# A change to a kernel

A Trainium2 kernel in Tile. Each change is traced through the code before it is run; then its result is given, and at the end why.

## The inputs

From the reference program:

~~~python
D_MODEL = 1024
BATCH = 1
SEQ = 1024
DEPTH = 2
N_MIXERS = 2
N_CONV_LAYERS = (DEPTH + 1) // 2
N_ATTN_LAYERS = DEPTH // 2
WIDTH = D_MODEL
N_PROJ = 4
CONV_K = 3
N_DIFF_HEADS = 8
HEAD_DIM = 64
V_DIM = 2 * HEAD_DIM
N_MAPS = 2 * N_DIFF_HEADS
NUM_BUCKETS = 32
MAX_EXACT = NUM_BUCKETS // 2
REL_MAX_DIST = 128
Q_BLOCK = 128
RMS_EPS = 1e-6
kernel_name = "hybrid_shortconv_diffattn_trunk"
_drawn_inputs = setup_inputs
def setup_inputs(seed: int = 0) -> dict:
    key = jax.random.key(seed)
    ks = jax.random.split(key, 13)
    f32 = jnp.float32
    x = jax.random.normal(ks[0], (BATCH, SEQ, D_MODEL), f32)
    norm_g = 1.0 + 0.02 * jax.random.normal(ks[1], (DEPTH, D_MODEL), f32)
    w_in = jax.random.normal(ks[2], (DEPTH, D_MODEL, N_PROJ * WIDTH), f32) * D_MODEL ** -0.5
    w_out = jax.random.normal(ks[3], (DEPTH, WIDTH, D_MODEL), f32) * WIDTH ** -0.5
    conv_w = jax.random.normal(ks[4], (N_CONV_LAYERS, WIDTH, CONV_K), f32) * CONV_K ** -0.5
    lambda_q1 = 0.1 * jax.random.normal(ks[5], (N_ATTN_LAYERS, HEAD_DIM), f32)
    lambda_k1 = 0.1 * jax.random.normal(ks[6], (N_ATTN_LAYERS, HEAD_DIM), f32)
    lambda_q2 = 0.1 * jax.random.normal(ks[7], (N_ATTN_LAYERS, HEAD_DIM), f32)
    lambda_k2 = 0.1 * jax.random.normal(ks[8], (N_ATTN_LAYERS, HEAD_DIM), f32)
    subln_g = 1.0 + 0.02 * jax.random.normal(ks[9], (N_ATTN_LAYERS, V_DIM), f32)
    rel_bias = 0.5 * jax.random.normal(ks[10], (NUM_BUCKETS, N_MAPS), f32)
    final_g = 1.0 + 0.02 * jax.random.normal(ks[11], (D_MODEL,), f32)
    return {"x": x, "norm_g": norm_g, "w_in": w_in, "w_out": w_out, "conv_w": conv_w,
            "lambda_q1": lambda_q1, "lambda_k1": lambda_k1, "lambda_q2": lambda_q2,
            "lambda_k2": lambda_k2, "subln_g": subln_g, "rel_bias": rel_bias,
            "final_g": final_g}
def setup_inputs(seed=0):
    import zlib
    import numpy as np
    out = dict(_drawn_inputs(seed))
    spreads = {}
    factors = {'lambda_q1': 64.0,
     'lambda_q2': 3.051,
     'lambda_k2': 4.731,
     'subln_g': 21.768,
     'final_g': 8.003}
    for name, (base, spread) in spreads.items():
        noise = np.random.default_rng([zlib.crc32(name.encode()), seed]).standard_normal(out[name].shape)
        drawn = base * np.exp(spread * noise) if base else spread * noise
        out[name] = __import__('jax').numpy.asarray(drawn.astype(out[name].dtype))
    for name, factor in factors.items():
        out[name] = (out[name] * factor).astype(out[name].dtype)
    return out
~~~

## The kernel

This version passes the check below.

~~~python
import math
from contextlib import ExitStack
import numpy as np
import concourse.bass as bass
import concourse.tile as tile
from concourse import mybir
from concourse._compat import with_exitstack
from concourse.masks import make_identity
F32 = mybir.dt.float32
F32R = mybir.dt.float32r
F16 = mybir.dt.float16
AF = mybir.ActivationFunctionType
ALU = mybir.AluOpType
AX = mybir.AxisListType.X
PSUM = bass.MemoryType.PSUM
DRAM = bass.MemoryType.DRAM
P = 128
D = 1024
S = 1024
KC = D // P
NH = 8
HD = 64
NMAPS = 16
NBUCK = 32
EPS = 1e-6
LAM_INIT = 0.8 - 0.6 * math.exp(-0.3)
MASK = -3.0e38
STRIP = 384
class Ring:
    def __init__(self, pool, tags):
        self.pool, self.tags, self.n = pool, tags, 0
    def tile(self, shape, dtype, name):
        tag = self.tags[self.n % len(self.tags)]
        self.n += 1
        return self.pool.tile(shape, dtype, tag=tag, name=name)
@with_exitstack
def trunk(ctx: ExitStack, tc: tile.TileContext, a: dict, out: bass.AP):
    nc = tc.nc
    V, A, G, T = nc.vector, nc.scalar, nc.gpsimd, nc.tensor
    dma = nc.sync.dma_start
    def f(t):
        return t.bitcast(F32)
    const = ctx.enter_context(tc.tile_pool(name="const", bufs=1))
    xp = ctx.enter_context(tc.tile_pool(name="xp", bufs=KC))
    wp = ctx.enter_context(tc.tile_pool(name="wp", bufs=1))
    sl = ctx.enter_context(tc.tile_pool(name="sl", bufs=1))
    sm = ctx.enter_context(tc.tile_pool(name="sm", bufs=1))
    dram = ctx.enter_context(tc.tile_pool(name="dram", bufs=1, space=DRAM))
    psm = ctx.enter_context(tc.tile_pool(name="psm", bufs=2, space=PSUM))
    pss = ctx.enter_context(tc.tile_pool(name="pss", bufs=2, space=PSUM))
    psa = ctx.enter_context(tc.tile_pool(name="psa", bufs=2, space=PSUM))
    WARM = 10
    def ring(name, n):
        return Ring(sl, [f"{name}{i}" for i in range(n)])
    r_k, r_q, r_v, r_v1, r_z = ring("k", 4), ring("q", 5), ring("v", 4), ring("u", 2), ring("z", 2)
    r_p1, r_p2, r_at = ring("pa", 2), ring("pb", 2), ring("at", 4)
    y_tags = r_k.tags + r_q.tags + r_v.tags + r_v1.tags + r_at.tags[:1]
    free = r_z.tags + r_p1.tags + r_p2.tags + r_at.tags[1:]
    g_sb = const.tile([P, 2, KC], F32, name="g_sb")
    dma(out=g_sb, in_=a["norm_g"])
    ident = const.tile([P, P], F32, name="ident")
    ident16 = const.tile([P, P], F16, name="ident16")
    ones_r = const.tile([P, P], F32R, name="ones_r")
    ones = f(ones_r)
    neghalf = const.tile([P, KC], F32, name="neghalf")
    cw = const.tile([P, KC, 3], F32, name="cw")
    fg = const.tile([P, KC], F32, name="fg")
    gsub = const.tile([P, 1], F32, name="gsub")
    rcol = const.tile([P, KC], F32, name="rcol")
    r_bc = const.tile([P, S], F32, name="r_bc")
    def constants():
        make_identity(nc, ident)
        V.tensor_copy(out=ident16, in_=ident)
        V.memset(neghalf, 1.0)
        V.tensor_copy(out=ones_r, in_=neghalf[:, 0:1].to_broadcast([P, P]))
        V.memset(neghalf, -0.5)
        dma(out=cw, in_=a["conv_w"])
        V.tensor_scalar(out=cw, in0=cw, scalar1=0.5, scalar2=None, op0=ALU.mult)
        dma(out=fg, in_=a["final_g"])
        dma(out=gsub, in_=a["subln_g"])
        V.tensor_scalar(out=gsub, in0=gsub, scalar1=0.5 * (1.0 - LAM_INIT), scalar2=None, op0=ALU.mult)
    zero = sl.tile([P, 512], F16, tag=free[0], name="zero")
    V.memset(zero, 0.0)
    warm = psa.tile([P, 512], F32, tag="av", name="warm")
    for i in range(WARM):
        T.matmul(warm, lhsT=zero[:, :P], rhs=zero, start=True, stop=True)
    def unit(src, dst=None, raw=None, lo=None):
        wr = wp.tile([P, D], F32, tag="wr", bufs=1, name="wr") if raw is None else raw
        dma(out=wr, in_=src)
        wh, wl = dst or [wp.tile([P, D], F32R, tag=t, bufs=2, name=t) for t in ("wh", "wl")]
        with tc.high_priority():
            A.activation(out=wh, in_=wr, func=AF.Copy)
            (lo or G).tensor_tensor(out=wl, in0=wr, in1=f(wh), op=ALU.subtract)
        return wh, wl
    def mm3(ps, wh, wl, rh, rl, ranges, ks=range(KC)):
        for k in ks:
            s = slice(k * P, (k + 1) * P)
            for w, r in ((wh, rh), (wh, rl), (wl, rh)):
                for o, t, n in ranges:
                    T.matmul(ps[:, o:o + n], lhsT=w[:, s], rhs=r[k][:, t:t + n],
                             start=(k == 0 and r is rh and w is wh), stop=(k == KC - 1 and w is wl))
    HALF = (slice(0, 512), slice(512, 1024))
    FULL = ((0, 0, 512), (512, 512, 512))
    def new_x():
        xh = [xp.tile([P, S], F32R, tag="xh", name=f"xh{k}") for k in range(KC)]
        xl = [xp.tile([P, S], F32R, tag="xl", name=f"xl{k}") for k in range(KC)]
        return xh, xl
    def norm_cols(sqs, n, rdst):
        cps = psa.tile([P, 512], F32, tag="av", name="cps")
        for b in range(n):
            for i, sq in enumerate(sqs):
                T.matmul(cps[:, b:b + 1], lhsT=sq[:, b * P:(b + 1) * P], rhs=ones[:, 0:1],
                         start=(i == 0), stop=(i == len(sqs) - 1))
        ms = const.tile([P, KC], F32, tag="ms", bufs=1, name="ms")
        V.tensor_scalar(out=ms[:, :n], in0=cps[:, :n], scalar1=1.0 / D, scalar2=EPS, op0=ALU.mult, op1=ALU.add)
        G.tensor_tensor(out=rdst, in0=ms[:, :n], in1=neghalf[:, :n], op=ALU.pow)
    def norm_rows(rsrc, dst, n, tag):
        for b0 in range(0, n, 4):
            nb = min(4, n - b0)
            dg = sl.tile([P, nb, P], F32, tag=tag, name="dg")
            V.tensor_tensor(out=dg, in0=ident.unsqueeze(1).to_broadcast([P, nb, P]),
                            in1=rsrc[:, b0:b0 + nb].unsqueeze(2).to_broadcast([P, nb, P]), op=ALU.mult)
            bps = psa.tile([P, 512], F32, tag="av", name="bps")
            T.matmul(bps[:, :nb * P], lhsT=ones, rhs=dg.rearrange("p a b -> p (a b)"), start=True, stop=True)
            A.activation(out=dst[:, b0 * P:(b0 + nb) * P], in_=bps[:, :nb * P], func=AF.Copy)
        return bps
    x2d = dram.tile([KC, P, S], F32, name="x2d")
    yd = dram.tile([NH, 2, P, 512], F32, name="yd")
    stripd = dram.tile([NMAPS, STRIP], F32, name="stripd")
    t_r2, t_acc, t_sq, t_v, t_xr, t_t = free[0], free[1], free[2], free[3], free[4:6], free[6:8]
    r_xr, r_t = Ring(sl, t_xr), Ring(sl, t_t)
    xh, xl = new_x()
    w3 = [(sl.tile([P, D], F32R, tag=y_tags[7 + 3 * u], name="w3h"),
           sl.tile([P, D], F32R, tag=y_tags[8 + 3 * u], name="w3l"),
           sl.tile([P, D], F32, tag=y_tags[9 + 3 * u], name="w3r")) for u in range(3)]
    ps3 = [[(pss.tile([P, 1024], F32, tag="sc", name="big"), FULL)],
           [(pss.tile([P, 1024], F32, tag="sc", name="big"), FULL)],
           [(psm.tile([P, 512], F32, tag="mm", name="mm"), ((0, 0, 512),)),
            (psm.tile([P, 512], F32, tag="mm", name="mm"), ((0, 512, 512),))]]
    acc = sl.tile([P, S], F32, tag=t_acc, name="acc")
    xrs = {}
    def pieces(k):
        return HALF if k == 0 else (slice(0, S),)
    def load_x(k):
        xrs[k] = r_xr.tile([P, S], F32, name="xr")
        for s in pieces(k):
            dma(out=xrs[k][:, s], in_=a["xT"][k][:, s])
    def split_x(k):
        xr = xrs.pop(k)
        for s in pieces(k):
            V.tensor_scalar(out=xh[k][:, s], in0=xr[:, s], scalar1=g_sb[:, 0, k:k + 1], scalar2=None, op0=ALU.mult)
            V.scalar_tensor_tensor(out=xl[k][:, s], in0=xr[:, s], scalar=g_sb[:, 0, k:k + 1], in1=f(xh[k])[:, s],
                                   op0=ALU.mult, op1=ALU.subtract)
        if k == 0:
            A.activation(out=acc, in_=xr, func=AF.Square)
            return
        sq = sl.tile([P, S], F32, tag=t_sq, name="sq")
        A.activation(out=sq, in_=xr, func=AF.Square)
        G.tensor_tensor(out=acc, in0=acc, in1=sq, op=ALU.add)
    for k2 in range(0, KC, 2):
        s2 = slice(k2 * P, (k2 + 2) * P)
        for u, (wh, wl, wr) in enumerate(w3):
            dma(out=wr[:, s2], in_=a["w_in0"][u][:, s2])
            if u == 0:
                load_x(k2)
        load_x(k2 + 1)
        for u, (wh, wl, wr) in enumerate(w3):
            A.activation(out=wh[:, s2], in_=wr[:, s2], func=AF.Copy)
            G.tensor_tensor(out=wl[:, s2], in0=wr[:, s2], in1=f(wh)[:, s2], op=ALU.subtract)
        for k in (k2, k2 + 1):
            split_x(k)
            for (wh, wl, _), pts in zip(w3, ps3):
                for pt, rng in pts:
                    mm3(pt, wh, wl, xh, xl, rng, ks=(k,))
        if k2 == 0:
            constants()
    norm_cols([acc], KC, rcol)
    norm_rows(rcol, r_bc, KC, t_acc)
    r2 = sl.tile([P, S], F32, tag=t_r2, name="r2")
    V.tensor_tensor(out=r2, in0=r_bc, in1=r_bc, op=ALU.mult)
    yh = [sl.tile([P, S], F32R, tag=y_tags[2 * k], name=f"yh{k}") for k in range(KC)]
    yl = [sl.tile([P, S], F32R, tag=y_tags[2 * k + 1], name=f"yl{k}") for k in range(KC)]
    for c in range(KC):
        ps = {}
        for gi, gname in enumerate("cuzb"):
            if c == 0 and gi < 3:
                ps[gname] = [pt[:, o:o + 512] for pt, rng in ps3[gi] for o, _, _ in rng]
            else:
                wh, wl = unit(a["w_in0"][4 * c + gi])
                pt = pss.tile([P, 1024], F32, tag="sc", name="big")
                mm3(pt, wh, wl, xh, xl, FULL)
                ps[gname] = [pt[:, s] for s in HALF]
            if gname == "c":
                crs = []
                for i, s in enumerate(HALF):
                    cr = sm.tile([P, 512], F32, tag="hi", bufs=2, name="cr")
                    if c == 0:
                        A.activation(out=cr, in_=ps["c"][i], func=AF.Copy)
                    else:
                        V.tensor_tensor(out=cr, in0=ps["c"][i], in1=r2[:, s], op=ALU.mult)
                    crs.append(cr)
            elif gname == "u":
                v = sl.tile([P, S], F32, tag=t_v, name="v")
                for i, s in enumerate(HALF):
                    V.tensor_tensor(out=v[:, s], in0=ps["u"][i], in1=crs[i], op=ALU.mult)
                if c == 0:
                    V.tensor_tensor(out=v, in0=v, in1=r2, op=ALU.mult)
                t = r_t.tile([P, S], F32, name="t")
                G.tensor_scalar(out=t, in0=v, scalar1=cw[:, c, 2:3], scalar2=0.0, op0=ALU.mult, op1=ALU.add)
                for j in (1, 2):
                    V.scalar_tensor_tensor(out=t[:, j:], in0=v[:, :S - j], scalar=cw[:, c, 2 - j:3 - j],
                                           in1=t[:, j:], op0=ALU.mult, op1=ALU.add)
            elif gname == "z":
                zs = []
                for i, s in enumerate(HALF):
                    zr = sm.tile([P, 512], F32, tag="lo", bufs=2, name="zr")
                    V.tensor_tensor(out=zr, in0=ps["z"][i], in1=r_bc[:, s], op=ALU.mult)
                    th = sm.tile([P, 512], F32, tag=("dgh", "dgl")[i], name="th")
                    A.activation(out=th, in_=zr, func=AF.Tanh, scale=0.5)
                    V.scalar_tensor_tensor(out=th, in0=th, scalar=1.0, in1=zr, op0=ALU.add, op1=ALU.mult)
                    G.tensor_tensor(out=th, in0=th, in1=r_bc[:, s], op=ALU.mult)
                    zs.append(th)
                for i, s in enumerate(HALF):
                    G.tensor_tensor(out=t[:, s], in0=t[:, s], in1=zs[i], op=ALU.mult)
            else:
                for i, s in enumerate(HALF):
                    V.tensor_tensor(out=t[:, s], in0=ps["b"][i], in1=t[:, s], op=ALU.mult)
                A.activation(out=yh[c], in_=t, func=AF.Copy)
                V.tensor_tensor(out=yl[c], in0=t, in1=f(yh[c]), op=ALU.subtract)
    rb = sl.tile([NBUCK, NMAPS], F32, tag=t_r2, name="rb")
    dma(out=rb, in_=a["rel_bias"])
    oh = sl.tile([NBUCK, 256], F32, tag=t_sq, name="oh")
    dma(out=oh, in_=a["onehot"])
    bias_ps = psa.tile([P, 512], F32, tag="av", name="bias_ps")
    T.matmul(bias_ps[:NMAPS, :256], lhsT=rb, rhs=oh, start=True, stop=True)
    strip = sl.tile([NMAPS, STRIP], F32, tag=t_v, name="strip")
    V.memset(strip[:, :P - 1], MASK)
    V.tensor_copy(out=strip[:, P - 1:P + 255], in_=bias_ps[:NMAPS, :256])
    V.memset(strip[:, P + 255:], 0.0)
    dma(out=stripd, in_=strip)
    lq = sl.tile([P, 4, HD], F32, tag=t_r2, name="lq")
    dma(out=lq, in_=a["lam"].unsqueeze(0).partition_broadcast(P))
    lp = sl.tile([P, 2, HD], F32, tag=t_v, name="lp")
    V.tensor_tensor(out=lp, in0=lq[:, 0:4:2, :], in1=lq[:, 1:4:2, :], op=ALU.mult)
    ls = const.tile([P, 2], F32, name="ls")
    V.reduce_sum(out=ls, in_=lp, axis=AX)
    le = const.tile([P, 2], F32, name="le")
    A.activation(out=le, in_=ls, func=AF.Exp)
    lam = const.tile([P, 1], F32, name="lam")
    V.tensor_tensor(out=lam, in0=le[:, 0:1], in1=le[:, 1:2], op=ALU.subtract)
    V.tensor_scalar(out=lam, in0=lam, scalar1=LAM_INIT, scalar2=None, op0=ALU.add)
    lab = const.tile([P, 1], F32, name="lab")
    V.scalar_tensor_tensor(out=lab, in0=lam, scalar=-1.0, in1=lam, op0=ALU.mult, op1=ALU.max)
    V.tensor_scalar(out=lab, in0=lab, scalar1=1.0, scalar2=None, op0=ALU.add)
    V.reciprocal(out=lab, in_=lab)
    cc = const.tile([P, 1], F32, name="cc")
    V.tensor_scalar(out=cc, in0=lab, scalar1=2.0 ** 14, scalar2=None, op0=ALU.mult)
    nlam = const.tile([P, 1], F32, name="nlam")
    V.tensor_scalar(out=nlam, in0=lam, scalar1=-1.0, scalar2=None, op0=ALU.mult)
    ec2 = const.tile([P, 1], F32, name="ec2")
    V.tensor_scalar(out=ec2, in0=cc, scalar1=cc, scalar2=EPS, op0=ALU.mult, op1=ALU.mult)
    V.tensor_scalar(out=ec2, in0=ec2, scalar1=1e-37, scalar2=None, op0=ALU.max)
    xh, xl = new_x()
    acc = sl.tile([P, S], F32, tag=t_acc, name="acc")
    for d in range(KC):
        wh, wl = unit(a["w_out0"][d])
        xr = r_xr.tile([P, S], F32, name="xr")
        dma(out=xr, in_=a["xT"][d])
        pt = pss.tile([P, 1024], F32, tag="sc", name="big")
        mm3(pt, wh, wl, yh, yl, FULL)
        x2 = r_t.tile([P, S], F32, name="x2")
        V.tensor_tensor(out=x2, in0=pt, in1=xr, op=ALU.add)
        A.activation(out=xh[d], in_=x2, func=AF.Copy, scale=g_sb[:, 1, d:d + 1])
        V.scalar_tensor_tensor(out=xl[d], in0=x2, scalar=g_sb[:, 1, d:d + 1], in1=f(xh[d]),
                               op0=ALU.mult, op1=ALU.subtract)
        dma(out=x2d[d], in_=x2)
        if d == 0:
            A.activation(out=acc, in_=x2, func=AF.Square)
        else:
            sq = sl.tile([P, S], F32, tag=t_sq, name="sq")
            A.activation(out=sq, in_=x2, func=AF.Square)
            if d < KC - 1:
                G.tensor_tensor(out=acc, in0=acc, in1=sq, op=ALU.add)
    norm_cols([acc, sq], KC, rcol)
    norm_rows(rcol, r_bc, KC, t_acc)
    heads = [dict() for _ in range(NH)]
    def proj(src, halves=(0, 1)):
        wh, wl = unit(src)
        for half in halves:
            s = HALF[half]
            pt = psm.tile([P, 512], F32, tag="mm", name="mm")
            mm3(pt, wh, wl, xh, xl, ((0, s.start, 512),))
            yield half, s, pt
    def proj_z(h, keep=None):
        for half, s, pt in proj(a["w_in1"][2 * NH + h]):
            with tc.high_priority():
                zr = sm.tile([P, 512], F32, tag="tq", name="zr")
                V.tensor_tensor(out=zr, in0=pt, in1=r_bc[:, s], op=ALU.mult)
            th = sm.tile([P, 512], F32, tag="hi", bufs=2, name="th") if keep is None else keep[:, s]
            A.activation(out=th, in_=zr, func=AF.Tanh, scale=0.5)
            V.scalar_tensor_tensor(out=th, in0=th, scalar=1.0, in1=zr, op0=ALU.add, op1=ALU.mult)
            if keep is None:
                o = heads[h]["o"]
                G.tensor_tensor(out=o[:, s], in0=o[:, s], in1=th, op=ALU.mult)
                dma(out=yd[h, half], in_=o[:, s])
    def proj_qk(h, kind):
        if kind == "k":
            kt = heads[h]["k"] = [r_k.tile([P, S], F32R, name="kt") for m in range(2)]
        else:
            heads[h]["q"] = {}
        for half, s, pt in proj(a["w_in1"][(NH if kind == "k" else 0) + h], dict.fromkeys(g // 2 for g in order(h))):
            with tc.high_priority():
                tq = sm.tile([P, 512], F32, tag="tq", name="tq")
                if kind == "k":
                    V.scalar_tensor_tensor(out=tq, in0=pt, scalar=HD ** -0.5, in1=r_bc[:, s],
                                           op0=ALU.mult, op1=ALU.mult)
                else:
                    V.tensor_tensor(out=tq, in0=pt, in1=r_bc[:, s], op=ALU.mult)
                hi = sm.tile([P, 512], F32R, tag="hi", bufs=2, name="hi")
                lo = sm.tile([P, 512], F32R, tag="lo", bufs=2, name="lo")
                A.activation(out=hi, in_=tq, func=AF.Copy)
                G.tensor_tensor(out=lo, in0=tq, in1=f(hi), op=ALU.subtract)
            if kind == "k":
                for m in range(2):
                    ms = slice(m * HD, (m + 1) * HD)
                    dma(out=f(kt[m])[0:HD, s], in_=f(hi)[ms])
                    dma(out=f(kt[m])[HD:P, s], in_=f(lo)[ms])
                continue
            for g in (g for g in order(h) if g // 2 == half):
                qt = r_q.tile([P, 2, 2, 256], F32R, name="qt")
                heads[h]["q"][g] = qt
                ts = slice((g % 2) * 256, (g % 2 + 1) * 256)
                for m in range(2):
                    ms = slice(m * HD, (m + 1) * HD)
                    dma(out=f(qt)[0:HD, m, 0, :], in_=f(hi)[ms, ts])
                    dma(out=f(qt)[HD:P, m, 0, :], in_=f(lo)[ms, ts])
                    dma(out=f(qt)[0:HD, m, 1, :], in_=f(lo)[ms, ts])
                    dma(out=f(qt)[HD:P, m, 1, :], in_=f(hi)[ms, ts])
    def proj_v(j):
        vt = heads[2 * j]["v"] = heads[2 * j + 1]["v"] = []
        ws = [unit(a["w_v"][j, i]) for i in range(2)]
        for tp in range(KC // 2):
            if tp % 2 == 0:
                ring = r_v1 if tp else r_v
                vt.append([ring.tile([P, 4, 256], F32R, name="vt") for part in range(2)])
            vh, vl = (t[:, 2 * (tp % 2):2 * (tp % 2) + 2, :] for t in vt[tp // 2])
            pt = psm.tile([P, 2, 256], F32, tag="mm", name="mm")
            for i in range(2):
                ts = slice((2 * tp + i) * P, (2 * tp + i + 1) * P)
                for k in range(KC):
                    wh, wl = ws[k // 4]
                    kk = slice((k % 4) * 256, (k % 4 + 1) * 256)
                    T.matmul(pt[:, i, :], lhsT=xh[k][:, ts], rhs=wh[:, kk], start=(k == 0), stop=False)
                    T.matmul(pt[:, i, :], lhsT=xh[k][:, ts], rhs=wl[:, kk], start=False, stop=False)
                    T.matmul(pt[:, i, :], lhsT=xl[k][:, ts], rhs=wh[:, kk], start=False, stop=(k == KC - 1))
            with tc.high_priority():
                tv = sm.tile([P, 2, 256], F32, tag="tq", name="tv")
                V.tensor_tensor(out=tv, in0=pt, in1=rcol[:, 2 * tp:2 * tp + 2].unsqueeze(2).to_broadcast([P, 2, 256]),
                                op=ALU.mult)
                A.activation(out=vh, in_=tv, func=AF.Copy)
                G.tensor_tensor(out=vl, in0=tv, in1=f(vh), op=ALU.subtract)
    def scores(h, g, qi):
        hd = heads[h]
        qb = 2 * g + qi
        L = (qb + 1) * P
        n = 768 if qb == 4 else max(256, L)
        st = sm.tile([P, 2], F32, tag="st", bufs=4, name="st")
        p1_ = r_p1.tile([P, S], F32, name="p1")
        p2_ = r_p2.tile([P, S], F32, name="p2")
        for m, pm in enumerate((p1_, p2_)):
            sc = pss.tile([P, 1024], F32, tag="sc", name="sc")
            qt = hd["q"][g]
            kt = hd["k"][m]
            for c0 in range(0, n, 512):
                c1_ = min(n, c0 + 512)
                for var in range(2):
                    T.matmul(sc[:, c0:c1_], lhsT=qt[:, m, var, qi * P:(qi + 1) * P], rhs=kt[:, c0:c1_],
                             start=(var == 0), stop=(var == 1))
            near = slice(max(0, L - 256), L)
            nw = min(256, L)
            V.tensor_tensor(out=sc[:, near], in0=sc[:, near], in1=hd["bias"][m][:, nw - 1::-1], op=ALU.add)
            nm = sm.tile([P, 1], F32, tag="nm", bufs=4, name="nm")
            V.tensor_reduce(out=nm, in_=sc[:, :L], axis=AX, op=ALU.max, negate=True)
            A.activation(out=pm[:, :L], in_=sc[:, :L], func=AF.Exp, bias=nm, accum_out=st[:, m:m + 1])
        cs = sm.tile([P, 2], F32, tag="cs", bufs=2, name="cs")
        V.reciprocal(out=cs, in_=st)
        V.tensor_scalar(out=cs[:, 1:2], in0=cs[:, 1:2], scalar1=st[:, 0:1], scalar2=nlam, op0=ALU.mult, op1=ALU.mult)
        V.tensor_scalar(out=cs[:, 0:1], in0=cs[:, 0:1], scalar1=cc, scalar2=None, op0=ALU.mult)
        V.scalar_tensor_tensor(out=p1_[:, :L], in0=p2_[:, :L], scalar=cs[:, 1:2], in1=p1_[:, :L],
                               op0=ALU.mult, op1=ALU.add)
        p16 = p2_.bitcast(F16)
        ah, al = p16[:, :S], p16[:, S:]
        A.activation(out=ah[:, :L], in_=p1_[:, :L], func=AF.Copy, scale=cs[:, 0:1])
        V.scalar_tensor_tensor(out=al[:, :L], in0=p1_[:, :L], scalar=cs[:, 0:1], in1=ah[:, :L],
                               op0=ALU.mult, op1=ALU.subtract)
        hd["a", qb] = (ah, al)
    def transposes(h, g, qi, kg):
        hd = heads[h]
        qb = 2 * g + qi
        if qi == 0 and kg == 0:
            hd["at", g] = [[r_at.tile([P, 4, 256], F32R, name="at") for i in range(2)]
                           for _ in range(g // 2 + 1)]
        ats = hd["at", g]
        q0 = qi * P
        nb = min(4, qb + 1 - 4 * kg)
        tp = psa.tile([P, 2, 512], F16, tag="av", name="tr")
        for i, src in enumerate(hd["a", qb]):
            for b in range(nb):
                kb = 4 * kg + b
                T.transpose(tp[:, i, b * P:(b + 1) * P], in_=src[:, kb * P:(kb + 1) * P],
                            identity=ident16)
        for i in range(2):
            dst = ats[kg][i][:, 0:nb, q0:q0 + P]
            srcv = tp[:, i, :nb * P].rearrange("p (b q) -> p b q", q=P)
            with tc.high_priority():
                if (qb + kg + i) % 3 == 0:
                    V.tensor_copy(out=dst, in_=srcv)
                else:
                    A.activation(out=dst, in_=srcv, func=AF.Copy)
        kb = qb + 1
        if qi == 0 and kb // 4 == kg:
            for i in range(2):
                G.memset(f(ats[kg][i])[:, kb % 4, 0:P], 0.0)
    def values(h, g):
        hd = heads[h]
        es = slice((h % 2) * P, (h % 2 + 1) * P)
        ats = hd["at", g]
        av = psa.tile([P, 512], F32, tag="av", name="av")
        nk = 2 * g + 2
        for kb in range(nk):
            th, tl = (t[:, kb % 4, :] for t in ats[kb // 4])
            vh, vl = (t[:, kb % 4, es] for t in hd["v"][kb // 4])
            T.matmul(av[:, :256], lhsT=vh, rhs=th, start=(kb == 0), stop=False)
            T.matmul(av[:, :256], lhsT=vh, rhs=tl, start=False, stop=False)
            T.matmul(av[:, :256], lhsT=vl, rhs=th, start=False, stop=(kb == nk - 1))
        if "o" not in hd:
            hd["o"] = r_z.tile([P, S], F32, name="o")
        with tc.high_priority():
            A.activation(out=hd["o"][:, g * 256:(g + 1) * 256], in_=av[:, :256], func=AF.Copy)
    def head_norm(h, half):
        o = heads[h]["o"][:, HALF[half]]
        sq = sm.tile([P, 512], F32, tag="dgh", name="sqo")
        A.activation(out=sq, in_=o, func=AF.Square)
        cps = psa.tile([P, 512], F32, tag="av", name="ops")
        for i in range(4):
            T.matmul(cps[:, i:i + 1], lhsT=sq[:, i * P:(i + 1) * P], rhs=ones[:, 0:1], start=True, stop=True)
        rr = sm.tile([P, 4], F32, tag="rr", bufs=2, name="rr")
        V.tensor_scalar(out=rr, in0=cps[:, 0:4], scalar1=1.0 / P, scalar2=ec2, op0=ALU.mult, op1=ALU.add)
        G.tensor_tensor(out=rr, in0=rr, in1=neghalf[:, 0:4], op=ALU.pow)
        rh = sm.tile([P, 4], F32R, tag="rh", bufs=2, name="rh")
        G.tensor_copy(out=rh, in_=rr)
        G.tensor_tensor(out=rr, in0=rr, in1=f(rh), op=ALU.subtract)
        dgs = []
        for src, tag in ((f(rh), "dgh"), (rr, "dgl")):
            dg = sm.tile([P, 4, P], F32R, tag=tag, name="dg")
            G.tensor_tensor(out=dg, in0=ident.unsqueeze(1).to_broadcast([P, 4, P]),
                            in1=src.unsqueeze(2).to_broadcast([P, 4, P]), op=ALU.mult)
            dgs.append(dg.rearrange("p a b -> p (a b)"))
        yield
        bps = psa.tile([P, 512], F32, tag="av", name="ops")
        for i, dg in enumerate(dgs):
            T.matmul(bps, lhsT=ones_r, rhs=dg, start=(i == 0), stop=(i == 1))
        V.scalar_tensor_tensor(out=o, in0=bps, scalar=gsub, in1=o, op0=ALU.mult, op1=ALU.mult)
        yield
    norms = []
    def attention(h):
        heads[h]["bias"] = [sm.tile([P, 256], F32, tag="bias", bufs=3, name="bias") for m in range(2)]
        for m, bias in enumerate(heads[h]["bias"]):
            src = stripd[2 * h + m:2 * h + m + 1, :]
            dma(out=bias, in_=bass.AP(src.tensor, src.offset, [[1, P], [1, 256]]))
        for i, g in enumerate(order(h)):
            for qi in range(2):
                scores(h, g, qi)
                for kg in range(g // 2 + 1):
                    transposes(h, g, qi, kg)
            if i % 2 == 0 and norms:
                next(norms.pop())
            values(h, g)
            if i % 2:
                norms.append(head_norm(h, g // 2))
                next(norms[-1])
    AHEAD = 4000
    def order(h):
        return (3, 2, 1, 0) if h in DESC else (0, 1, 2, 3)
    DESC = (1, 3, 5)
    proj_qk(0, "k")
    proj_qk(0, "q")
    proj_v(0)
    for h in range(NH):
        with tc.high_priority(offset=AHEAD):
            attention(h)
        if h + 1 < NH:
            proj_qk(h + 1, "k")
            proj_qk(h + 1, "q")
        if h > 0:
            proj_z(h - 1)
        if h % 2 and h + 1 < NH:
            proj_v((h + 1) // 2)
    L7 = NH - 1
    next(norms.pop())
    sz7 = r_k.tile([P, S], F32, name="sz7")
    proj_z(L7, sz7)
    o7 = heads[L7]["o"]
    yh, yl = new_x()
    r_yr = Ring(sl, [r_k.tags[1], r_q.tags[r_q.n % 5]])
    def split_y(h, half, yr):
        s = HALF[half]
        A.activation(out=yh[h][:, s], in_=yr, func=AF.Copy)
        G.tensor_tensor(out=yl[h][:, s], in0=yr, in1=f(yh[h])[:, s], op=ALU.subtract)
    def fetch_y(half, r_yr):
        s = HALF[half]
        for h in range(L7):
            if h % 2 == 0:
                yr2 = r_yr.tile([P, 2, 512], F32, name="yr")
            dma(out=yr2[:, h % 2, :], in_=yd[h, half])
            split_y(h, half, yr2[:, h % 2, :])
        G.tensor_tensor(out=o7[:, s], in0=o7[:, s], in1=sz7[:, s], op=ALU.mult)
        split_y(L7, half, o7[:, s])
    def out_part(t0, n, x3s):
        ts = slice(t0, t0 + n)
        acc = sm.tile([P, n], F32, tag="tq", name="acc") if n == 512 else sm.tile([P, n], F32, tag="bias", bufs=3, name="acc")
        for d in range(KC):
            wh, wl = out_unit(d)
            xr = sm.tile([P, n], F32, tag="hi", bufs=2, name="xr")
            dma(out=xr, in_=x2d[d][:, ts])
            pt = psm.tile([P, 512], F32, tag="mm", name="mm")
            mm3(pt, wh, wl, yh, yl, ((0, t0, n),))
            with tc.high_priority():
                V.tensor_tensor(out=x3s[d], in0=pt[:, :n], in1=xr, op=ALU.add)
            if d == 0:
                A.activation(out=acc, in_=x3s[d], func=AF.Square)
            else:
                sq = sm.tile([P, n], F32, tag="dgh", name="sq")
                A.activation(out=sq, in_=x3s[d], func=AF.Square)
                if d < KC - 1:
                    G.tensor_tensor(out=acc, in0=acc, in1=sq, op=ALU.add)
            A.activation(out=x3s[d], in_=x3s[d], func=AF.Copy, scale=fg[:, d:d + 1])
        return acc, sq
    def finish(t0, n, x3s, accs):
        nb = n // P
        rc = const.tile([P, 4], F32, tag="rc", bufs=2, name="rc")
        norm_cols(accs, nb, rc[:, :nb])
        rps = norm_rows(rc, r_bc[:, t0:t0 + n], nb, r_p1.tags[0])
        for d in range(KC):
            if t0 + n == S and d % 3 < 2:
                V.tensor_tensor(out=x3s[d], in0=x3s[d], in1=rps[:, :n], op=ALU.mult)
            else:
                G.tensor_tensor(out=x3s[d], in0=x3s[d], in1=r_bc[:, t0:t0 + n], op=ALU.mult)
            dma(out=out[d][:, t0:t0 + n], in_=x3s[d])
    def x3_tiles(tags, n):
        x3s = []
        for tag in tags:
            x3 = sl.tile([P, 1024 // n, n], F32, tag=tag, name="x3")
            x3s += [x3[:, i, :] for i in range(1024 // n)]
        return x3s
    fetch_y(0, r_yr)
    q7 = [r_q.tags[(r_q.n + 1 + i) % 5] for i in range(4)]
    wtags = [None] * 4 + q7 + r_k.tags[2:] + r_at.tags + r_p2.tags
    wo = []
    def out_unit(d):
        if d == len(wo):
            dst = None if d < 2 else [sl.tile([P, D], F32R, tag=t, name="wo") for t in wtags[2 * d:2 * d + 2]]
            raw = r_yr.tile([P, D], F32, name="wr") if d % 2 else None
            wo.append(unit(a["w_out1"][d], dst, raw, G))
        return wo[d]
    x3a = x3_tiles(r_v.tags[:2] + r_z.tags[:1], 512)
    x3a += [sm.tile([P, 512], F32, tag="lo", bufs=2, name="x3") for _ in range(2)]
    accs = out_part(0, 512, x3a)
    fetch_y(1, r_yr)
    finish(0, 512, x3a, accs)
    for t0, tags in ((512, r_v.tags[2:]), (768, r_v1.tags)):
        x3b = x3_tiles(tags, 256)
        finish(t0, 256, x3b, out_part(t0, 256, x3b))
def _onehot():
    d = np.arange(256)
    large = 16 + (np.log(np.maximum(d, 1).astype(np.float32) / np.float32(16))
                  / np.float32(math.log(8.0)) * np.float32(16)).astype(np.int32)
    b = np.where(d < 16, d, np.minimum(large, NBUCK - 1))
    m = np.zeros((NBUCK, 256), np.float32)
    m[b, np.arange(256)] += 1.0
    m[NBUCK - 1] -= 1.0
    return m
def _layout(i):
    c = np.ascontiguousarray
    w_in, w_out = np.asarray(i["w_in"]), np.asarray(i["w_out"])
    w0 = w_in[0].reshape(KC, P, 4, KC, P)[:, :, [1, 2, 3, 0]]
    w1 = w_in[1].reshape(KC, P, 4, KC, P)
    ar = {
        "xT": c(np.asarray(i["x"])[0].T).reshape(KC, P, S),
        "w_in0": c(w0.transpose(3, 2, 1, 0, 4)).reshape(32, P, D),
        "w_in1": c(w1[:, :, [0, 1, 3]].transpose(2, 3, 1, 0, 4)).reshape(24, P, D),
        "w_v": c(w_in[1][:, 2 * D:3 * D].reshape(2, 4, P, 4, 256).transpose(3, 0, 2, 1, 4)).reshape(4, 2, P, D),
        "w_out0": c(w_out[0].reshape(KC, P, KC, P).transpose(2, 1, 0, 3)).reshape(KC, P, D),
        "w_out1": c(w_out[1].reshape(KC, P, KC, P).transpose(2, 1, 0, 3)).reshape(KC, P, D),
        "norm_g": c(np.asarray(i["norm_g"]).reshape(2, KC, P).transpose(2, 0, 1)),
        "final_g": c(np.asarray(i["final_g"]).reshape(KC, P).T),
        "conv_w": c(np.asarray(i["conv_w"])[0].reshape(KC, P, 3).transpose(1, 0, 2)),
        "subln_g": c(np.asarray(i["subln_g"])[0].reshape(P, 1)),
        "rel_bias": c(np.asarray(i["rel_bias"])),
        "lam": c(np.stack([np.asarray(i[n])[0] for n in ("lambda_q1", "lambda_k1", "lambda_q2", "lambda_k2")])),
        "onehot": _onehot(),
    }
    return ar
def kernel(**inputs):
    import concourse.bacc as bacc
    from concourse.bass_utils import run_bass_kernel_spmd as run
    nc = bacc.Bacc("TRN2", target_bir_lowering=False, num_devices=1)
    arrays, aps = {}, {}
    for name, arr in _layout(inputs).items():
        arrays[f"in_{name}"] = arr
        aps[name] = nc.dram_tensor(f"in_{name}", arr.shape, mybir.dt.from_np(arr.dtype), kind="ExternalInput").ap()
    out = nc.dram_tensor("out_T", (KC, P, S), F32, kind="ExternalOutput").ap()
    with tile.TileContext(nc, schedule_with_timeline_sim=True) as tc:
        trunk(tc, aps, out)
    r = run(nc, [arrays], core_ids=[0])
    got = np.asarray(r.results[0]["out_T"]).reshape(D, S)
    return np.ascontiguousarray(got.T).reshape(1, S, D)
~~~

## The check

Each version is built for the chip and then run in the instruction-level simulator with its race detector on. The run must end, and the outputs must be finite and agree with the reference within bounds. A version can fail by a data race, a semaphore race, a deadlock, NaN or inf, wrong values, a read of memory that it has not written, or a refusal by the build. The simulator fills memory that was never written with NaN and refuses most reads of bytes that still belong to an earlier tile. Tile gives a tile its slot at its first write; tiles of one tag take their slots in the order in which the code first writes them, while other ready work may be reordered; a deadlock over slots is found when the kernel is built.

## Change 1, to the kernel above

~~~diff
--- before.py
+++ after.py
@@ -9,6 +9,7 @@
 F32 = mybir.dt.float32
 F32R = mybir.dt.float32r
 F16 = mybir.dt.float16
+I32 = mybir.dt.int32
 AF = mybir.ActivationFunctionType
 ALU = mybir.AluOpType
 AX = mybir.AxisListType.X
@@ -52,14 +53,13 @@
     WARM = 10
     def ring(name, n):
         return Ring(sl, [f"{name}{i}" for i in range(n)])
-    r_k, r_q, r_v, r_v1, r_z = ring("k", 4), ring("q", 5), ring("v", 4), ring("u", 2), ring("z", 2)
-    r_p1, r_p2, r_at = ring("pa", 2), ring("pb", 2), ring("at", 4)
-    y_tags = r_k.tags + r_q.tags + r_v.tags + r_v1.tags + r_at.tags[:1]
-    free = r_z.tags + r_p1.tags + r_p2.tags + r_at.tags[1:]
+    r_k, r_q, r_v, r_z = ring("k", 4), ring("q", 5), ring("v", 4), ring("z", 2)
+    r_p1, r_p2, r_w = ring("pa", 6), ring("pb", 3), ring("w", 1)
+    y_tags = r_k.tags + r_q.tags + r_v.tags + r_p2.tags
+    free = r_z.tags + r_p1.tags + r_w.tags
     g_sb = const.tile([P, 2, KC], F32, name="g_sb")
     dma(out=g_sb, in_=a["norm_g"])
     ident = const.tile([P, P], F32, name="ident")
-    ident16 = const.tile([P, P], F16, name="ident16")
     ones_r = const.tile([P, P], F32R, name="ones_r")
     ones = f(ones_r)
     neghalf = const.tile([P, KC], F32, name="neghalf")
@@ -70,7 +70,6 @@
     r_bc = const.tile([P, S], F32, name="r_bc")
     def constants():
         make_identity(nc, ident)
-        V.tensor_copy(out=ident16, in_=ident)
         V.memset(neghalf, 1.0)
         V.tensor_copy(out=ones_r, in_=neghalf[:, 0:1].to_broadcast([P, P]))
         V.memset(neghalf, -0.5)
@@ -337,13 +336,30 @@
                     dma(out=f(qt)[0:HD, m, 1, :], in_=f(lo)[ms, ts])
                     dma(out=f(qt)[HD:P, m, 1, :], in_=f(hi)[ms, ts])
     def proj_v(j):
-        vt = heads[2 * j]["v"] = heads[2 * j + 1]["v"] = []
+        vh, vl = (r_v.tile([P, KC, 256], F16, name="vt") for part in range(2))
         ws = [unit(a["w_v"][j, i]) for i in range(2)]
+        nps = psa.tile([P, 512], F32, tag="av", name="nps")
+        for k in range(KC):
+            if k % 2 == 0:
+                sqw = sm.tile([P, 2, 256], F32R, tag="lo", bufs=2, name="sqw")
+            A.activation(out=sqw[:, k % 2, :], in_=f(ws[k // 4][0])[:, (k % 4) * 256:(k % 4 + 1) * 256],
+                         func=AF.Square, scale=g_sb[:, 1, k:k + 1])
+            T.matmul(nps[:, :256], lhsT=ones_r, rhs=sqw[:, k % 2, :], start=(k == 0), stop=(k == KC - 1))
+        aux = r_w.tile([P, 3, 256], F32, name="aux")
+        srow = aux[:, 0, :]
+        half = aux[:, 1, :].bitcast(I32)
+        V.tensor_scalar(out=half, in0=nps[:, :256].bitcast(I32), scalar1=24, scalar2=None, op0=ALU.logical_shift_right)
+        V.tensor_scalar(out=half, in0=half, scalar1=-1, scalar2=199, op0=ALU.mult, op1=ALU.add)
+        V.tensor_scalar(out=srow.bitcast(I32), in0=half, scalar1=23, scalar2=None, op0=ALU.logical_shift_left)
+        sd = aux[:, 2, :].rearrange("p (a b) -> p a b", b=P)
+        G.tensor_tensor(out=sd, in0=srow.rearrange("p (a b) -> p a b", b=P),
+                        in1=ident.unsqueeze(1).to_broadcast([P, 2, P]), op=ALU.mult)
+        us = sm.tile([P, 2], F32, tag="us", bufs=2, name="us")
+        V.reduce_sum(out=us, in_=sd, axis=AX)
+        V.reciprocal(out=us, in_=us)
+        for h in (2 * j, 2 * j + 1):
+            heads[h]["v"] = vh, vl, us[:, h % 2:h % 2 + 1]
         for tp in range(KC // 2):
-            if tp % 2 == 0:
-                ring = r_v1 if tp else r_v
-                vt.append([ring.tile([P, 4, 256], F32R, name="vt") for part in range(2)])
-            vh, vl = (t[:, 2 * (tp % 2):2 * (tp % 2) + 2, :] for t in vt[tp // 2])
             pt = psm.tile([P, 2, 256], F32, tag="mm", name="mm")
             for i in range(2):
                 ts = slice((2 * tp + i) * P, (2 * tp + i + 1) * P)
@@ -353,12 +369,14 @@
                     T.matmul(pt[:, i, :], lhsT=xh[k][:, ts], rhs=wh[:, kk], start=(k == 0), stop=False)
                     T.matmul(pt[:, i, :], lhsT=xh[k][:, ts], rhs=wl[:, kk], start=False, stop=False)
                     T.matmul(pt[:, i, :], lhsT=xl[k][:, ts], rhs=wh[:, kk], start=False, stop=(k == KC - 1))
+            bs = slice(2 * tp, 2 * tp + 2)
             with tc.high_priority():
                 tv = sm.tile([P, 2, 256], F32, tag="tq", name="tv")
-                V.tensor_tensor(out=tv, in0=pt, in1=rcol[:, 2 * tp:2 * tp + 2].unsqueeze(2).to_broadcast([P, 2, 256]),
-                                op=ALU.mult)
-                A.activation(out=vh, in_=tv, func=AF.Copy)
-                G.tensor_tensor(out=vl, in0=tv, in1=f(vh), op=ALU.subtract)
+                for i in range(2):
+                    V.scalar_tensor_tensor(out=tv[:, i, :], in0=pt[:, i, :], scalar=rcol[:, 2 * tp + i:2 * tp + i + 1],
+                                           in1=srow, op0=ALU.mult, op1=ALU.mult)
+                A.activation(out=vh[:, bs, :], in_=tv, func=AF.Copy)
+                G.tensor_tensor(out=vl[:, bs, :], in0=tv, in1=vh[:, bs, :], op=ALU.subtract)
     def scores(h, g, qi):
         hd = heads[h]
         qb = 2 * g + qi
@@ -389,54 +407,28 @@
         V.scalar_tensor_tensor(out=p1_[:, :L], in0=p2_[:, :L], scalar=cs[:, 1:2], in1=p1_[:, :L],
                                op0=ALU.mult, op1=ALU.add)
         p16 = p2_.bitcast(F16)
-        ah, al = p16[:, :S], p16[:, S:]
-        A.activation(out=ah[:, :L], in_=p1_[:, :L], func=AF.Copy, scale=cs[:, 0:1])
-        V.scalar_tensor_tensor(out=al[:, :L], in0=p1_[:, :L], scalar=cs[:, 0:1], in1=ah[:, :L],
-                               op0=ALU.mult, op1=ALU.subtract)
-        hd["a", qb] = (ah, al)
-    def transposes(h, g, qi, kg):
-        hd = heads[h]
-        qb = 2 * g + qi
-        if qi == 0 and kg == 0:
-            hd["at", g] = [[r_at.tile([P, 4, 256], F32R, name="at") for i in range(2)]
-                           for _ in range(g // 2 + 1)]
-        ats = hd["at", g]
-        q0 = qi * P
-        nb = min(4, qb + 1 - 4 * kg)
-        tp = psa.tile([P, 2, 512], F16, tag="av", name="tr")
-        for i, src in enumerate(hd["a", qb]):
-            for b in range(nb):
-                kb = 4 * kg + b
-                T.transpose(tp[:, i, b * P:(b + 1) * P], in_=src[:, kb * P:(kb + 1) * P],
-                            identity=ident16)
-        for i in range(2):
-            dst = ats[kg][i][:, 0:nb, q0:q0 + P]
-            srcv = tp[:, i, :nb * P].rearrange("p (b q) -> p b q", q=P)
-            with tc.high_priority():
-                if (qb + kg + i) % 3 == 0:
-                    V.tensor_copy(out=dst, in_=srcv)
-                else:
-                    A.activation(out=dst, in_=srcv, func=AF.Copy)
-        kb = qb + 1
-        if qi == 0 and kb // 4 == kg:
-            for i in range(2):
-                G.memset(f(ats[kg][i])[:, kb % 4, 0:P], 0.0)
+        ah, al = p16[:, :L], p16[:, L:2 * L]
+        A.activation(out=ah, in_=p1_[:, :L], func=AF.Copy, scale=cs[:, 0:1])
+        V.scalar_tensor_tensor(out=al, in0=p1_[:, :L], scalar=cs[:, 0:1], in1=ah, op0=ALU.mult, op1=ALU.subtract)
+        at = p1_.bitcast(F16).rearrange("p (b q) -> p b q", q=P)
+        dma(out=at[:, :2 * qb + 2, :], in_=p16[:, :2 * L], transpose=True)
+        hd["at", qb] = at
     def values(h, g):
         hd = heads[h]
         es = slice((h % 2) * P, (h % 2 + 1) * P)
-        ats = hd["at", g]
+        vh, vl, us = hd["v"]
         av = psa.tile([P, 512], F32, tag="av", name="av")
-        nk = 2 * g + 2
-        for kb in range(nk):
-            th, tl = (t[:, kb % 4, :] for t in ats[kb // 4])
-            vh, vl = (t[:, kb % 4, es] for t in hd["v"][kb // 4])
-            T.matmul(av[:, :256], lhsT=vh, rhs=th, start=(kb == 0), stop=False)
-            T.matmul(av[:, :256], lhsT=vh, rhs=tl, start=False, stop=False)
-            T.matmul(av[:, :256], lhsT=vl, rhs=th, start=False, stop=(kb == nk - 1))
+        for qi in range(2):
+            qb = 2 * g + qi
+            at = hd["at", qb]
+            for kb in range(qb + 1):
+                for v, r in ((vh, kb), (vh, qb + 1 + kb), (vl, kb)):
+                    T.matmul(av[:, qi * P:(qi + 1) * P], lhsT=v[:, kb, es], rhs=at[:, r, :],
+                             start=(kb == 0 and r == 0 and v is vh), stop=(kb == qb and v is vl))
         if "o" not in hd:
             hd["o"] = r_z.tile([P, S], F32, name="o")
         with tc.high_priority():
-            A.activation(out=hd["o"][:, g * 256:(g + 1) * 256], in_=av[:, :256], func=AF.Copy)
+            A.activation(out=hd["o"][:, g * 256:(g + 1) * 256], in_=av[:, :256], func=AF.Copy, scale=us)
     def head_norm(h, half):
         o = heads[h]["o"][:, HALF[half]]
         sq = sm.tile([P, 512], F32, tag="dgh", name="sqo")
@@ -471,8 +463,6 @@
         for i, g in enumerate(order(h)):
             for qi in range(2):
                 scores(h, g, qi)
-                for kg in range(g // 2 + 1):
-                    transposes(h, g, qi, kg)
             if i % 2 == 0 and norms:
                 next(norms.pop())
             values(h, g)
@@ -482,7 +472,7 @@
     AHEAD = 4000
     def order(h):
         return (3, 2, 1, 0) if h in DESC else (0, 1, 2, 3)
-    DESC = (1, 3, 5)
+    DESC = ()
     proj_qk(0, "k")
     proj_qk(0, "q")
     proj_v(0)
@@ -555,7 +545,7 @@
         return x3s
     fetch_y(0, r_yr)
     q7 = [r_q.tags[(r_q.n + 1 + i) % 5] for i in range(4)]
-    wtags = [None] * 4 + q7 + r_k.tags[2:] + r_at.tags + r_p2.tags
+    wtags = [None] * 4 + r_v.tags[:2] + q7 + r_k.tags[2:] + r_w.tags + r_p2.tags
     wo = []
     def out_unit(d):
         if d == len(wo):
@@ -563,12 +553,12 @@
             raw = r_yr.tile([P, D], F32, name="wr") if d % 2 else None
             wo.append(unit(a["w_out1"][d], dst, raw, G))
         return wo[d]
-    x3a = x3_tiles(r_v.tags[:2] + r_z.tags[:1], 512)
+    x3a = x3_tiles(r_v.tags[2:] + r_z.tags[:1], 512)
     x3a += [sm.tile([P, 512], F32, tag="lo", bufs=2, name="x3") for _ in range(2)]
     accs = out_part(0, 512, x3a)
     fetch_y(1, r_yr)
     finish(0, 512, x3a, accs)
-    for t0, tags in ((512, r_v.tags[2:]), (768, r_v1.tags)):
+    for t0, tags in ((512, r_p1.tags[1:3]), (768, r_p1.tags[3:5])):
         x3b = x3_tiles(tags, 256)
         finish(t0, 256, x3b, out_part(t0, 256, x3b))
 def _onehot():
~~~

### Trace

1. Hunks in diff order.
 - `I32` is added.
 - The rings become k4, q5, v4, z2, pa6, pb3, w1. `y_tags` and `free` are rebuilt, and `ident16` is dropped.
 - `proj_v`: V tiles become F16 `[P, KC, 256]`. New are `sqw` (tag "lo"), `nps` (tag "av"), `aux` (tag w0), `us` (bufs=2), and a per-column scale `srow`.
 - `scores`: `ah` and `al` are packed at `:L` and `L:2L`, then a DMA transpose goes from `p2_` into `p1_`. `transposes` is removed.
 - `values`: one accumulation group per `qi`, with `scale=us` on evacuation.
 - `DESC = ()`. The tail tags `wtags`, `x3a` and `x3b` move.

2. Tag counts. Before: 4+5+4+2+2+2+2+4 = 25 tags in `sl`. After: 4+5+4+2+6+3+1 = 25. Each is at most 4 KiB: F16 `[P,8,256]` is 4096 B and `aux` is 3072 B. `ident16` frees 256 B and `us` is tiny, so space does not grow. `y_tags` is 4+5+4+3 = 16, as `y_tags[2*k+1]` and the `w3` index 15 need. `free` is 2+6+1 = 9, with indices up to 7 used: z0, z1, pa0 to pa5. These overlap no entry of `y_tags`.

3. The scale. `nps[:, :256]` sums `ones_r.T @ sqw` over k = 0..7, so every partition holds sum_d (g_d w[d,e])^2. The slice `(k % 4) * 256` of `ws[k // 4]` matches the one used by the V matmuls. `sqw` is written at k%2 before each matmul, and four tiles pass through the two "lo" slots. `w_in` has variance 1/D, so the sum is near 1 and the biased exponent is 126 or 127. `>> 24` gives 63, -63+199 = 136, and `<< 23` gives the float 2^9 = 512. A sum in [2,4) gives 64, then 135, then 256.

4. Are those integer operations legal? Shifts stand alone in their instructions, separate from the mult/add. The Trainium skill's DVE page on raw-bit mode says logical shifts are exact on the 32-bit lane, and arithmetic is fp32, exact below 2^24; 63 and 136 are small. 136<<23 is below 2^31 and is produced by a shift, never by arithmetic. The PSUM operand is a read of a 4-byte dtype, and each instruction has at most one PSUM input.

5. Does 512 overflow F16? A normalized row has norm about 32, so by Cauchy |v| is at most about 32·sqrt(sum). For sum below 2 the product stays below 32·1.41·512 ≈ 23170. In [2,4) it is at most 64·256 = 16384. Both are under 65504. The residual `vl` is about 2^-11 of `vh`, well above F16's smallest step at this scale, so hi+lo keeps roughly 22 bits.

6. Undoing the scale. `sd` multiplies `srow` viewed `[P,2,128]` by the identity, and `reduce_sum` leaves us[p,a] = srow[a*128+p]. The output partition of `av` is the value column inside `es`, with a = h%2, so `scale=us` with slice `h % 2` picks the right column. The reciprocal of a power of two is exact. `us` has two buffers. `proj_v(j+1)` comes after `attention(2j+1)` in code, and j+2 comes after the last reader of j, so no old value is held past its slot.

7. `aux` has one slot. It is first written by the shift into plane 1, plane 0 next, plane 2 last. `srow` is last read at tp=3 of the same `proj_v`, and the next `aux` follows in code. `ident` is on every partition by then. This closes.

8. `scores` bytes. `p2_` is last read as fp32 by the combine into `p1_`; afterwards `ah` fills bytes 0..2L and `al` 2L..4L. At qb=0, L=128: bytes 0..512. At qb=4, L=640: 2560 of 4096. At qb=7, L=1024: 4096 exactly. `p16[:, :2*L]` is therefore fully written. The transpose writes `at[:, :2*qb+2, :]`, which is (2qb+2)·256 B = 4L bytes of `p1_`, after both readers of `p1_`. Source and destination are different tiles.

9. Is the transpose legal? `dma` is `nc.sync.dma_start`, an HWDGE queue. The skill's DMA page asks for an SBUF destination, a 2-byte dtype, partitions a multiple of 16 and 32-byte alignment: F16, 128 and tile starts meet them. Could two streams corrupt each other? Every transpose issues from SP, so there is one stream. The input is `[128, 2L]` and the output `[128, 2qb+2, 128]`, natural as out[p,b,q] = in[q, b*128+p]. The printed lines do not define the 3-D output form, so that remains a residual risk.

10. `values`. Block r=kb is `ah`, and r=qb+1+kb is `al`, up to 2qb+1. At qb=0 the order is (vh,0) start, (vh,1), (vl,0) stop. At qb=7, kb=7 it reads r=7, 15, 7. `start` is true once per group: with `v is vh`, r==0 happens only at kb=0, and qb+1 is never 0. Does qi=1's start spoil qi=0? It clears only written bits over the bank, and qi=0 has no later matmul, so its data stays. The old zero block for kb=qb+1 is not read any more. Both matmul operands are F16.

11. Lifetimes. An `at` lives in `p1_` until `values`; two are live per g and six slots exist. `p2_` ends at its DMA. `vh`/`vl` take two of four v tags per pair, so pair j+2 waits on pair j, finished earlier in code. `nps` in "av" is freed by the first shift, whose inputs are all earlier in code. `o` tiles keep the two z slots with `proj_z(h-1)` before `attention(h+1)`. With `DESC` empty, q tile i of h+1 needs at most tile i-1 of h. No slot cycle appears.

12. Tail. `wtags` is 4+2+4+2+1+3 = 16: d=2 uses v0,v1; d=3,4 use q7; d=5 uses k2,k3; d=6 uses w0,pb0; d=7 uses pb1,pb2. `r_q.n` = 32, so `r_yr` holds k1 and q2, while q7 is 3,4,0,1. `sz7` is k0. `x3a` takes v2,v3,z0 plus two "lo", making 8. `x3b` takes pa1,pa2 and then pa3,pa4, 8 slices each. `dg` uses pa0. No persistent tile shares a tag with a later allocation.

13. Weighing. No certain fault was found. The riskiest access is the DMA transpose into `p1_`; `dma(out=at[:, :2 * qb + 2, :], in_=p16[:, :2 * L], transpose=True)` matches its byte counts and the block indices in `values`. The integer exponent chain is second. The forecast is a pass, with leftover risk in the builder's handling of the transpose shape.

Verdict before the run: it passes the check (chance of passing: 77 in 100).

### Result

The version passed the check.

## Why change 1 passed

A near version was refused by the build:

~~~text
ValueError: Not enough space for pool "sm" with 18.5 kb per partition, max_allocated=0 in MemoryType.SB. There was 18.25 kb per partition left
  Pool allocated at kernel.py:47
  line 601, in kernel: trunk(tc, aps, out)
~~~

From that version to this one:

~~~diff
--- before.py
+++ after.py
@@ -10,4 +10,5 @@
 F32R = mybir.dt.float32r
 F16 = mybir.dt.float16
+I32 = mybir.dt.int32
 AF = mybir.ActivationFunctionType
 ALU = mybir.AluOpType
@@ -339,15 +340,17 @@
         ws = [unit(a["w_v"][j, i]) for i in range(2)]
         nps = psa.tile([P, 512], F32, tag="av", name="nps")
-        for i in range(2):
-            sqw = r_w.tile([P, 4, 256], F32R, name="sqw")
-            for k in range(4):
-                A.activation(out=sqw[:, k, :], in_=f(ws[i][0])[:, k * 256:(k + 1) * 256], func=AF.Square,
-                             scale=g_sb[:, 1, 4 * i + k:4 * i + k + 1])
-            for k in range(4):
-                T.matmul(nps[:, :256], lhsT=ones_r, rhs=sqw[:, k, :], start=(i + k == 0), stop=(i * k == 3))
-        srow = sm.tile([P, 256], F32, tag="srow", name="srow")
-        V.tensor_scalar(out=srow, in0=nps[:, :256], scalar1=2.0 ** -18, scalar2=1e-37, op0=ALU.mult, op1=ALU.max)
-        G.tensor_tensor(out=srow, in0=srow, in1=neghalf[:, 0:1].to_broadcast([P, 256]), op=ALU.pow)
-        sd = r_w.tile([P, 2, P], F32, name="sd")
+        for k in range(KC):
+            if k % 2 == 0:
+                sqw = sm.tile([P, 2, 256], F32R, tag="lo", bufs=2, name="sqw")
+            A.activation(out=sqw[:, k % 2, :], in_=f(ws[k // 4][0])[:, (k % 4) * 256:(k % 4 + 1) * 256],
+                         func=AF.Square, scale=g_sb[:, 1, k:k + 1])
+            T.matmul(nps[:, :256], lhsT=ones_r, rhs=sqw[:, k % 2, :], start=(k == 0), stop=(k == KC - 1))
+        aux = r_w.tile([P, 3, 256], F32, name="aux")
+        srow = aux[:, 0, :]
+        half = aux[:, 1, :].bitcast(I32)
+        V.tensor_scalar(out=half, in0=nps[:, :256].bitcast(I32), scalar1=24, scalar2=None, op0=ALU.logical_shift_right)
+        V.tensor_scalar(out=half, in0=half, scalar1=-1, scalar2=199, op0=ALU.mult, op1=ALU.add)
+        V.tensor_scalar(out=srow.bitcast(I32), in0=half, scalar1=23, scalar2=None, op0=ALU.logical_shift_left)
+        sd = aux[:, 2, :].rearrange("p (a b) -> p a b", b=P)
         G.tensor_tensor(out=sd, in0=srow.rearrange("p (a b) -> p a b", b=P),
                         in1=ident.unsqueeze(1).to_broadcast([P, 2, P]), op=ALU.mult)
~~~

The change comes closest to breaking on space in pool "sm". By the printed shapes, "hi", "lo", "dgh", "dgl" and "tq" take 4, 4, 2, 2 and 2 KiB, and "bias" takes 3 KiB, which is 17 KiB. The small tags "st", "cs", "nm", "rr", "rh" and "us" have 16 buffers of 32 bytes, another 512 bytes. The passing pool is therefore 17.5 KiB.

The near version added `srow = sm.tile([P, 256], F32, tag="srow", name="srow")`, 1 KiB more. That gives exactly the 18.5 kb of the message, against 18.25 kb left.

The deciding line is `aux = r_w.tile([P, 3, 256], F32, name="aux")`, with `srow = aux[:, 0, :]`. It places the row in tag w0 of "sl", which must be 4 KiB anyway for the `wo` tiles, and `aux` needs 3 KiB of it. `sqw` moves to tag "lo" at 2 KiB, that tag's existing size, so it costs "sm" nothing. That leaves 0.75 KiB of "sm" unused.

The rule comes from the message: a pool must fit in what the earlier pools leave per partition. The 32-byte padding is the language's documented rule, and the sum agrees with the message.

The pass also runs the exponent chain and the DMA transpose in the simulator. With these inputs each column sum is near 1, so only the chain's 512 case is exercised. Neither has been run on a chip.

The trace in hindsight. The forecast was right. Step 2 decided the space question: 25 tags in "sl" before and after, 256 bytes freed by `ident16`, and 64 bytes added by `us`. It did not total "sm", where the near version failed, but its claim that space does not grow holds.

Recounted and correct are the scale 512 or 256 in step 3, the bounds 23170 and 16384 in step 5, the 4L bytes in step 8, and the 16 `wtags` in step 12.

Step 9 rested partly on a guess about the 3-D output form of the transpose; the pass settles that for the build and the simulator. Correct values say little about the column order of the diagonal extraction in step 6: with these inputs `srow` is 512 in every column, so a wrong column would give the same `us`. That step rests on the reading of the code.

To carry over. When a change adds scratch tiles to a nearly full pool, total that pool by tag, buffer count and padded size, and see whether each new tile takes a new tag or fits inside a slot already sized for a larger tile.
